# A change to a kernel

A Trainium2 kernel in Tile. Each change is traced through the code before it is run; then its result is given, and at the end why.

## The inputs

From the reference program:

~~~python
D_MODEL = 1024
BATCH = 1
SEQ = 512
DEPTH = 1
CHUNK = 64
HGRN_WIDTH = D_MODEL // 2
CONV_WIDTH = D_MODEL - HGRN_WIDTH
HGRN_EXPAND = 128
HGRN_HEADS = HGRN_WIDTH // HGRN_EXPAND
HGRN_HEAD_V = HGRN_WIDTH // HGRN_HEADS
CONV_KERNEL = 31
IN_COLS = 4 * HGRN_WIDTH + 2 * CONV_WIDTH
N_EXPERTS = 16
N_EXPERT_GROUPS = 4
EXPERTS_PER_GROUP = N_EXPERTS // N_EXPERT_GROUPS
TOP_K = 2
D_EXPERT = D_MODEL // 2
ALPHA = (2 * DEPTH) ** 0.25
BETA = (8 * DEPTH) ** -0.25
EPS = 1e-5
kernel_name = "hybrid_hgrn2_conformer_conv_grouped_moe_deepnorm"
_first_inputs = setup_inputs
_narrow_inputs = setup_inputs
~~~

The reference program's inputs, by name, type and shape:

~~~text
x: float32 [1, 512, 1024]
c: float32 [1, 1024]
ada_w: float32 [1, 1024, 6144]
ada_b: float32 [1, 6144]
w_in: float32 [1, 1024, 3072]
b_in: float32 [1, 3072]
hgrn_lb: float32 [1, 512]
hgrn_norm_w: float32 [1, 128]
conv_w: float32 [1, 31, 512]
conv_b: float32 [1, 512]
conv_ln_g: float32 [1, 512]
conv_ln_b: float32 [1, 512]
w_out: float32 [1, 1024, 1024]
b_out: float32 [1, 1024]
ln1_g: float32 [1, 1024]
ln1_b: float32 [1, 1024]
router_w: float32 [1024, 16]
router_bias: float32 [16]
w_gate: float32 [1, 16, 1024, 512]
w_up: float32 [1, 16, 1024, 512]
w_down: float32 [1, 16, 512, 1024]
ln2_g: float32 [1, 1024]
ln2_b: float32 [1, 1024]
~~~

## The kernel

This version passes the check below. Parts that the changes do not touch are left out, as marked.

~~~python
import math
from contextlib import ExitStack
from types import SimpleNamespace
import concourse.bass as bass
import concourse.tile as tile
from concourse import mybir
F32 = mybir.dt.float32
F32R = mybir.dt.float32r
F16 = mybir.dt.float16
BF16 = mybir.dt.bfloat16
I32 = mybir.dt.int32
AF = mybir.ActivationFunctionType
OP = mybir.AluOpType
AX = mybir.AxisListType
ET = mybir.EngineType
PSUM = bass.MemoryType.PSUM
T = 512
D = 1024
# ... lines 19 to 21 left out
EPS = 1e-5
def bcast_rows(ap, n, parts=128):
    return bass.AP(tensor=ap.tensor, offset=ap.offset, ap=[[0, parts], [1, n]])
def router(nc, tc, K, work, psum, lg_ps):
# ... lines 26 to 48 left out
    v.tensor_reduce(gm, gs, axis=AX.X, op=OP.max)
    eq = work.tile([128, 4, 4], F32, name="eq")
    v.tensor_tensor(eq, gs, gm[:, :, None].to_broadcast([128, 4, 4]), op=OP.is_equal)
    v.tensor_tensor(eq, eq, K.gcode[:, None, :].to_broadcast([128, 4, 4]), op=OP.mult)
    v.tensor_reduce(gm, eq, axis=AX.X, op=OP.max)
    v.tensor_tensor(eq, eq, gm[:, :, None].to_broadcast([128, 4, 4]), op=OP.is_equal)
    v.tensor_tensor(sel, sel, eq.rearrange("p t g -> p (t g)")[:, :, None].to_broadcast([128, 16, 4]), op=OP.mult)
# ... lines 56 to 58 left out
    pc = psum.tile([128, 2, 64], F32, name="pc")
# ... lines 60 to 62 left out
    v.tensor_tensor(code, sel3, K.eidx[:, None, :].to_broadcast([128, 4, 16]), op=OP.mult)
    hi = work.tile([128, 4], F32, name="hi")
    v.tensor_reduce(hi, code, axis=AX.X, op=OP.max)
    sel1 = work.tile([128, 4, 16], F32, name="sel1")
    v.tensor_tensor(sel1, code, hi[:, :, None].to_broadcast([128, 4, 16]), op=OP.is_equal)
# ... lines 68 to 70 left out
    v.tensor_reduce(ws[:, 0, :], wv, axis=AX.X, op=OP.add)
    v.tensor_tensor(wv, sel1, sg, op=OP.mult)
    v.tensor_reduce(ws[:, 1, :], wv, axis=AX.X, op=OP.add)
# ... lines 74 to 76 left out
    v.tensor_tensor(ws[:, 0, :], ws[:, 0, :], ws[:, 1, :], op=OP.subtract)
# ... lines 78 to 86 left out
    v.tensor_tensor(K.cnt, cnt, K.ebase, op=OP.subtract)
    pos = work.tile([128, 4, 16], F32, name="pos")
    v.tensor_tensor(pos, car, pc[:, 0, :].rearrange("p (t e) -> p t e", t=4), op=OP.add)
    slot = work.tile([128, 2, 4], F32, name="slot")
    ps_ = work.tile([128, 4, 16], F32, name="ps_")
    v.tensor_tensor(ps_, sel3, pos, op=OP.mult)
    v.tensor_reduce(slot[:, 0, :], ps_, axis=AX.X, op=OP.add)
    v.tensor_tensor(ps_, sel1, pos, op=OP.mult)
    v.tensor_reduce(slot[:, 1, :], ps_, axis=AX.X, op=OP.add)
    v.tensor_tensor(slot[:, 0, :], slot[:, 0, :], slot[:, 1, :], op=OP.subtract)
    v.tensor_copy(K.slot, slot)
    for n, iot, dst, nc_ in ((32, K.iota32, K.dst32, 256), (64, K.iota64, K.dst64, 128)):
# ... lines 99 to 101 left out
        col = work.tile([128, 2, 4], F32, name="col", bufs=2)
        v.tensor_scalar(loi, K.slot, n - 1, None, op0=OP.bitwise_and)
        v.tensor_copy(lo, loi)
        v.tensor_tensor(col, slot, lo, op=OP.subtract)
        pi = psum.tile([128, nc_], F32, name="pi")
        i = 0
        for k in range(2):
            for t in range(4):
                oh = work.tile([128, 128], F16, name="oh", bufs=3)
                v.tensor_scalar(oh, iot, lo[:, k, t:t + 1], None, op0=OP.is_equal)
                rh = work.tile([128, nc_], F16, name=f"rh{n}", bufs=3)
                v.tensor_scalar(rh, K.iotac[:, 0:256:n // 32], col[:, k, t:t + 1], K.tokc[:, k, t:t + 1],
                                op0=OP.is_equal, op1=OP.mult)
                nc.tensor.matmul(pi, oh, rh, start=i == 0, stop=i == 7)
# ... lines 116 to 119 left out
        if n == 32:
            v.scalar_tensor_tensor(dst, pi, K.qm4, pad, op0=OP.add, op1=OP.add)
            v.tensor_scalar(K.idx, dst, 2047, None, op0=OP.bitwise_and)
        else:
            half = work.tile([128, nc_], F32, name="half")
            v.tensor_scalar(half, pi, 0.5, K.hm2, op0=OP.mult, op1=OP.add)
            v.tensor_tensor(dst, half, pad, op=OP.add)
def ident_const(nc, K, C, W):
    v, g = nc.vector, nc.gpsimd
    io = W.tile([128, 128], I32, name="io")
    g.iota(io, pattern=[[1, 128]], base=0, channel_multiplier=-1)
    K.ident = C.tile([128, 128], F32, name="ident")
    v.tensor_scalar(K.ident, io, 0.0, None, op0=OP.is_equal)
    K.rexp = C.tile([128, 4], F32, name="rexp")
    v.memset(K.rexp, -0.5)
def moe_consts(nc, K, C, W):
    v, g = nc.vector, nc.gpsimd
    io = W.tile([128, 128], I32, name="io")
    g.iota(io, pattern=[[1, 128]], base=0, channel_multiplier=-1)
    K.tri = C.tile([128, 128], BF16, name="tri")
    v.tensor_scalar(K.tri, io, 0.0, None, op0=OP.is_gt)
    K.onesb = C.tile([128, 128], BF16, name="onesb")
    v.memset(K.onesb, 1.0)
    io2 = W.tile([128, 256], I32, name="io2")
    g.iota(io2, pattern=[[32, 256]], base=0, channel_multiplier=0)
    K.iota256 = C.tile([128, 256], F16, name="iota256")
    v.tensor_copy(K.iota256, io2)
    K.iotac = K.iota256
    io6 = W.tile([128, 2, 64], I32, name="io6")
    g.iota(io6, pattern=[[0, 2], [1, 64]], base=0, channel_multiplier=0)
    K.iota64 = C.tile([128, 128], F16, name="iota64")
    v.tensor_copy(K.iota64, io6.rearrange("p a b -> p (a b)"))
    io3 = W.tile([128, 4, 32], I32, name="io3")
    g.iota(io3, pattern=[[0, 4], [1, 32]], base=0, channel_multiplier=0)
    K.iota32 = C.tile([128, 128], F16, name="iota32")
    v.tensor_copy(K.iota32, io3.rearrange("p a b -> p (a b)"))
    io4 = W.tile([128, 2, 4], I32, name="io4")
    g.iota(io4, pattern=[[2048, 2], [512, 4]], base=4, channel_multiplier=4)
    K.tokc = C.tile([128, 2, 4], F32, name="tokc")
    v.tensor_copy(K.tokc, io4)
    io5 = W.tile([128, 1], I32, name="io5")
    g.iota(io5, pattern=[[0, 1]], base=0, channel_multiplier=1)
    K.qm4 = C.tile([128, 1], F32, name="qm4")
    K.hm2 = C.tile([128, 1], F32, name="hm2")
    K.pad32 = C.tile([128, 1], F32, name="pad32")
    K.pad64 = C.tile([128, 1], F32, name="pad64")
# ... lines 166 to 170 left out
    v.tensor_scalar(K.pad32, K.pad32, K.qm4, 4096.0, op0=OP.subtract, op1=OP.add)
    v.tensor_scalar(K.pad64, K.pad64, K.hm2, 2048.0, op0=OP.subtract, op1=OP.add)
    K.gcode = C.tile([128, 4], F32, name="gcode")
    K.rank0 = C.tile([128, 16, 4], F32, name="rank0")
    K.eidx = C.tile([128, 16], F32, name="eidx")
    K.ebase = C.tile([128, 16], F32, name="ebase")
# ... lines 177 to 182 left out
    K.rbias = C.tile([128, 16], F32, name="rbias")
    K.wk = C.tile([128, 2, 4], F32, name="wk")
    K.slot = C.tile([128, 2, 4], I32, name="slot_i")
    K.cnt = C.tile([128, 16], I32, name="cnt_i")
def moe_tables(K, C):
    K.idx = C.tile([128, 256], I32, name="idx_i")
    K.dst32 = C.tile([128, 256], I32, name="dst32")
    K.dst64 = C.tile([128, 128], I32, name="dst64")
    K.g2q = C.tile([128, 256], F32, name="g2q")
    K.g2h = C.tile([128, 512], F32, name="g2h")
def moe_loads(nc, K, wp, w_gate, w_up, w_down):
    def load(e):
        gu, dn = [], []
        for k in range(8):
# ... lines 197 to 199 left out
            gu.append(w)
        for f in range(4):
            w = wp.tile([128, 1024], F32, name="wt")
            nc.sync.dma_start(w, w_down[e, f * 128:(f + 1) * 128, :])
            dn.append(w)
        return gu, dn
    return load
def moe(nc, tc, K, work, psum, wload, wpre, u2d, ysd):
    v, g, s, pe = nc.vector, nc.gpsimd, nc.scalar, nc.tensor
    u2q = u2d.rearrange("t (q c) -> (t q) c", q=4)
    W = dict(wpre)
    XE = [work.tile([128, 256], F32, name=f"xe{i}", bufs=1) for i in range(4)]
    HB = [work.tile([128, 256], F32, name=f"hb{i}", bufs=1) for i in range(4)]
    def gather(e, b):
        xg = work.tile([128, 256], F32, name="xg", bufs=6) if b < 2 else XE[b % 4]
        c = e * 16 + b
        g.indirect_dma_start(out=xg, out_offset=None, in_=u2q,
                             in_offset=bass.IndirectOffsetOnAxis(ap=K.idx[:, c:c + 1], axis=0))
        return xg
    def gu(e, b, xgs, hb):
# ... lines 220 to 223 left out
        pt = psum.tile([128, 2, 4, m], F32, name="pt", bufs=2)
        for i, xg in enumerate(xgs):
            for c in range(2):
                pe.transpose(pt[:, c, :, 32 * i:32 * i + 32], xg[:, c * 128:(c + 1) * 128], K.ident)
        xT = work.tile([128, 2, 4, m], F32, name="xT", bufs=2)
        v.tensor_copy(xT, pt)
        pg = psum.tile([128, 2, cw], F32, name="pg", bufs=2)
# ... lines 231 to 236 left out
        sl = work.tile([128, cw], F32, name="sl", bufs=2)
        s.activation(sl, pg[:, 0, :], AF.Silu)
        h = HB[hb][:, :cw]
        v.tensor_tensor(h, pg[:, 1, :], sl, op=OP.mult)
        return e, b, n, hb
    def dn(e, b, n, hb):
# ... lines 243 to 246 left out
        ph = psum.tile([128, n, 128], F32, name="ph", bufs=2)
        for c in range(n):
            pe.transpose(ph[:, c, :], h[:, c * 128:(c + 1) * 128], K.ident)
        hT = work.tile([128, n, 128], F32, name="hT", bufs=2)
        v.tensor_copy(hT, ph)
        dw = 1024 // nt
        po = psum.tile([128, dw], F32, name="po", bufs=2)
        wd = W[e][1]
        for f in range(4):
            j, c = divmod(f, n)
            for q in range(nt):
                pe.matmul(po[m * q:m * q + m, :], hT[:, c, j * m:j * m + m], wd[f][:, dw * q:dw * q + dw],
                          start=f == 0, stop=f == 3)
        o = work.tile([128, dw], F32, name="o", bufs=2)
        v.tensor_tensor(o, po, K.g2q if n == 1 else K.g2h, op=OP.mult)
        dst, c = (K.dst32, e * 16 + b) if n == 1 else (K.dst64, e * 8 + b // 2)
        g.indirect_dma_start(out=ysd.rearrange("r (q c) -> (r q) c", c=dw),
                             out_offset=bass.IndirectOffsetOnAxis(ap=dst[:, c:c + 1], axis=0), in_=o, in_offset=None)
    engines = (ET.PE, ET.Activation, ET.DVE, ET.Pool)
    def extras(e, first, second):
        n_e = nc.values_load(K.cnt[0:1, e:e + 1], engines=engines, min_val=0, max_val=512)
        def level(b, prev, xgs):
            hb = next(i for i in (0, 1) if i != prev[3])
# ... lines 270 to 276 left out
            if nx is None:
# ... lines 278 to 299 left out
def layer_stats(nc, K, work, z, n, tag):
    v = nc.vector
    st = work.tile([128, n // 512, 6], F32, name=tag + "st", bufs=2)
    for i in range(n // 512):
        v.bn_stats(st[:, i, :], z[:, i * 512:(i + 1) * 512])
    mv = work.tile([128, 3], F32, name=tag + "mv", bufs=2)
    v.bn_aggr(mv[:, 0:2], st.rearrange("p a b -> p (a b)"))
    v.tensor_scalar(mv[:, 1:2], mv[:, 1:2], EPS, None, op0=OP.add)
    nc.gpsimd.tensor_tensor(mv[:, 2:3], mv[:, 1:2], K.rexp[:, 0:1], op=OP.pow)
    return mv[:, 0:1], mv[:, 2:3]
def tail(nc, tc, K, work, ysd, out):
    v, g = nc.vector, nc.gpsimd
    rows = []
    for k in range(2):
        for t in range(4):
            r = work.tile([128, 1024], F32, name=f"r{k}", bufs=2)
            nc.sync.dma_start(r, ysd[k * 512 + t * 128:k * 512 + (t + 1) * 128, :])
            rows.append(r)
    for t in range(4):
        z = K.x1a[:, t, :]
        v.scalar_tensor_tensor(z, rows[t], K.wk[:, 0, t:t + 1], z, op0=OP.mult, op1=OP.add)
    for t in range(4):
        z = K.x1a[:, t, :]
        v.scalar_tensor_tensor(z, rows[4 + t], K.wk[:, 1, t:t + 1], z, op0=OP.mult, op1=OP.add)
        mean, rstd = layer_stats(nc, K, work, z, 1024, "f")
        y = work.tile([128, 1024], F32, name="yo", bufs=2)
        v.scalar_tensor_tensor(y, z, mean, K.ln2g, op0=OP.subtract, op1=OP.mult)
        v.scalar_tensor_tensor(y, y, rstd, K.ln2b, op0=OP.mult, op1=OP.add)
        nc.sync.dma_start(out[t * 128:(t + 1) * 128, :], y)
NCH = 8
Q4 = 11
# ... lines 331 to 345 stand in the diff
    cw = W.tile([31, 512], F32, name="cw")
    nc.gpsimd.dma_start(cw, I["conv_w"][0])
# ... lines 348 to 358 stand in the diff
    v.tensor_copy(K.convw.rearrange("p m j -> p (m j)"), pw[:, :124])
    K.nbf = C.tile([128, 4], F32, name="nbf")
    v.tensor_scalar(K.nbf, K.cols[:, 4:8], -1.0, None, op0=OP.mult)
class Views:
    def __init__(self, alloc):
        self.alloc = alloc
    def tile(self, shape, dt, name):
        n = math.prod(shape[1:])
        t = self.alloc()[:shape[0], :n]
        if dt != F32:
            t = t.bitcast(dt)
        if len(shape) == 3:
            t = t.rearrange("p (a b) -> p a b", a=shape[1])
        return t
# ... lines 373 to 382 stand in the diff
        return A.tile([128, 512], F32, name="t2", bufs=T2)
    def q4():
        return A.tile([128, 1024], F32, name="q4", bufs=Q4)
    def q4pair():
        a = [q4() for _ in range(2)]
        return [a[i // 2][:, (i % 2) * 512:(i % 2 + 1) * 512] for i in range(4)]
    def w4():
        return A.tile([128, 1024], F32, name="w4", bufs=W4)
    V = Views(t2)
    CV = Views(lambda: A.tile([128, 512], F32, name="cv", bufs=4))
    crow = V.tile([8, 128], F32, "crow")
    s.dma_start(crow, I["c"].rearrange("o (r c) -> (o r) c", c=128))
    X = K.X
    U = A.tile([128, 16, 512], F32R, name="U")
    ab = I["ada_b"]
    x_t = I["x"].rearrange("(t p) d -> t p d", p=128)
    xns = []
    for t in range(4):
        xt = q4()
        nc.sync.dma_start(xt, x_t[t])
        xns.append(xt)
    def ada_load(part, i, ring):
        k, c0 = i // 2, part * 2048 + (i % 2) * 1024
        w = ring()
        nc.sync.dma_start(w, I["ada_w"][k * 128:(k + 1) * 128, c0:c0 + 1024])
        return w
    def ada_mul(pa, i, w):
        for jj in range(2):
            j = (i % 2) * 2 + jj
            pe.matmul(pa[32 * j:32 * j + 32, :], condr[:, i // 2, :], w[:, jj * 512:(jj + 1) * 512],
                      start=i < 2, stop=i >= 14)
    def ada_bias(part, b_):
        g.dma_start(b_, bass.AP(tensor=ab.tensor, offset=ab.offset + part * 2048, ap=[[512, 4], [0, 32], [1, 512]]))
        return b_
    early = [ada_load(0, i, q4 if i < 7 else w4) for i in range(11)]
    ident_const(nc, K, K.C, V)
    pc = ms()
    pe.transpose(pc[:, :8], crow, K.ident[:8, :8])
    cond = A.tile([128, 8], F32, name="cond")
    s.activation(cond, pc[:, :8], AF.Sigmoid)
    v.tensor_tensor(cond, cond, pc[:, :8], op=OP.mult)
    condr = A.tile([128, 8, 32], F32, name="condr")
    v.tensor_copy(condr, cond[:, :, None].to_broadcast([128, 8, 32]))
    rows, cw = load_smalls(nc, K, CV, I)
    bias1 = ada_bias(0, A.tile([128, 512], F32, name="cv", bufs=4))
    pa = ms()
    for i in range(4):
        ada_mul(pa, i, early[i])
    st = [layer_stats(nc, K, A, xns[0], 1024, "x")]
    for t in range(4):
        if t < 3:
            st.append(layer_stats(nc, K, A, xns[t + 1], 1024, "x"))
        mean, rstd = st[t]
        v.tensor_scalar(xns[t], xns[t], mean, rstd, op0=OP.subtract, op1=OP.mult)
    for k in range(8):
        p = pj()
        for t in range(4):
            pe.transpose(p[:, t * 128:(t + 1) * 128], xns[t][:, k * 128:(k + 1) * 128], K.ident)
        s.activation(X[:, k, :], p, AF.Copy)
        if k < 7:
            ada_mul(pa, 4 + k, early[4 + k])
    for i in range(11, 16):
        early.append(ada_load(0, i, q4 if i < 15 else w4))
    turn_smalls(nc, K, K.C, psum, rows, cw)
    moe_consts(nc, K, K.C, V)
    mix_consts(nc, K, K.C, V)
    for i in range(11, 16):
        ada_mul(pa, i, early[i])
    mrow = t2()
    v.tensor_tensor(mrow, pa, bias1, op=OP.add)
    pm = ms()
    for c in range(4):
        pe.transpose(pm[:, c * 128:(c + 1) * 128], mrow[:, c * 128:(c + 1) * 128], K.ident)
    mcol = A.tile([128, 4, 4], F32, name="mcol")
    v.tensor_copy(mcol, pm.rearrange("p (c j r) -> p c j r", c=4, j=4)[:, :, :, 0])
    v.tensor_scalar(mcol[:, :, 2:4], mcol[:, :, 2:4], 1.0, None, op0=OP.add)
    def modulated(k):
        sh, sc = mcol[:, k % 4, k // 4:k // 4 + 1], mcol[:, k % 4, 2 + k // 4:3 + k // 4]
        s.activation(U[:, k, :], X[:, k, :], AF.Identity, bias=sh, scale=sc)
        v.tensor_scalar(X[:, k, :], X[:, k, :], sc, sh, op0=OP.mult, op1=OP.add)
        v.tensor_tensor(U[:, 8 + k, :], X[:, k, :], U[:, k, :].bitcast(F32), op=OP.subtract)
    w_in, w_out = I["w_in"], I["w_out"]
    srcs = [w_in[st * 256:(st + 1) * 256, gi * 512:(gi + 1) * 512] for gi in (4, 5, 1, 0, 2, 3) for st in range(4)]
    srcs += [w_out[st * 256:(st + 1) * 256, n * 512:(n + 1) * 512] for n in range(2) for st in range(4)]
    raws, parts = {}, {}
    ahead = [26]
    def fetch(i):
        if i < ahead[0] and i not in raws:
            raws[i] = w4().rearrange("p (k n) -> p k n", k=2)
            nc.sync.dma_start(raws[i], srcs[i].rearrange("(k p) n -> p k n", p=128))
    def split(i, eng=None):
        if i < len(srcs) and i not in parts:
            fetch(i)
            if i == 31:
                H, L = (A.tile([128, 1024], F32, name="w4", bufs=W4).bitcast(F32R).rearrange("p (k n) -> p k n", k=2)
                        for _ in range(2))
            else:
                H = A.tile([128, 2, 512], F32R, name="wH", bufs=WB)
                L = A.tile([128, 2, 512], F32R, name="wL", bufs=WB)
            s.activation(H, raws[i], AF.Copy)
            (eng or g).tensor_tensor(L, raws[i], H.bitcast(F32), op=OP.subtract)
            parts[i] = H, L
    def step(i, out, channel_major):
# ... lines 486 to 495 stand in the diff
                    prods = ((U[:, k, sl], H[:, kk, :]), (U[:, k, sl], L[:, kk, :]), (U[:, 8 + k, sl], H[:, kk, :]))
# ... lines 497 to 513 stand in the diff
    split(0)
    modulated(0)
    modulated(1)
    split(1)
    for k in range(2, 8):
        modulated(k)
    ap_ = A.tile([128, 4, 542], F32, name="apad")
    g.memset(ap_[:, :, 0:30], 0.0)
    ca = []
    for m, p in enumerate(project(0, True)):
        t_ = A.tile([128, 512], F32, name="cv", bufs=4)
        s.activation(t_, p, AF.Identity, bias=col(K, "b_in", 16 + m))
        ca.append(t_)
    for m, p in enumerate(project(1, True)):
        sgm = t2()
# ... lines 529 to 535 stand in the diff
    part = [A.tile([128, 512], F32, name="cpart", bufs=4) for _ in range(4)]
    nd = 31 - NACT
    def conv_act(m, j):
        def f():
            pr = part[m] if j == nd else t2()
# ... lines 541 to 546 stand in the diff
            w = K.convw[:, m, j:j + 1]
            if j == 0:
                v.tensor_scalar(acc[m], ap_[:, m, 0:512], w, col(K, "conv_b", m), op0=OP.mult, op1=OP.add)
# ... lines 550 to 579 stand in the diff
        v.scalar_tensor_tensor(q_[h], pq[h], col(K, "b_in", h), sgm, op0=OP.add, op1=OP.mult)
    dec = A.tile([128, 4, NCH], F32, name="dec")
    ext = A.tile([128, 4, 2, NCH], F32, name="ext")
    def decays(h):
        b = bs[h]
        bf = b.rearrange("p c i -> p (c i)")
        nc.sync.dma_start(spill[0, h], bf)
        nc.sync.dma_start(spill[1, h], q_[h])
        nc.sync.dma_start(spill[2, h], kk_[h])
# ... lines 589 to 626 stand in the diff
                          for x in (p, q_[h], SC[h], K.cmask4))
        for t in range(4):
            sl = slice(t * 128, (t + 1) * 128)
            pe.matmul(p5[:, t, :, 1, :], kk_[h][:, sl], q5[:, t, :, 1, :], start=True, stop=True)
            for c in range(2):
                r = t * 128 + c * 64
                pe.matmul(p[64 * c:64 * c + 32, r:r + 32], kk_[h][:, r:r + 32], q_[h][:, r:r + 32], start=True, stop=True)
        for c in range(2):
            v.copy_predicated(m5[:, :, c, 1, :], c5[:, :, c, 1, :], p5[:, :, c, 1, :])
# ... lines 636 to 687 stand in the diff
                      skip_group_check=True)
            for i in range(2):
                c = 2 * t + i
# ... lines 691 to 706 stand in the diff
                                   so[t][:, h * 128:(h + 1) * 128], op0=OP.mult, op1=OP.mult)
        return ha
    def turn(h, ha):
# ... lines 710 to 777 stand in the diff
        ga, be = col(K, "conv_ln_g", m), col(K, "conv_ln_b", m)
# ... lines 779 to 785 stand in the diff
    nc.sync.dma_start(xz, I["x"].rearrange("(t p) d -> p t d", p=128))
    bc = {}
    for nm, src in (("bo", I["b_out"]), ("g1", modd[0:2, :]), ("sh2", modd[2:4, :]), ("sc2", modd[4:6, :]),
# ... lines 789 to 842 stand in the diff
        sl = slice(t * 128, (t + 1) * 128)
        for k in range(8):
            H, L = parts[28 + k // 2]
# ... lines 846 to 851 stand in the diff
            norm2(t - 1)
        if t >= 2:
            logits(t - 2)
    norm2(3)
    logits(2)
    logits(3)
def general(nc, tc, K, A, ms, bad, spill, SC, t2):
    v, g, s, pe = nc.vector, nc.gpsimd, nc.scalar, nc.tensor
    flag = nc.values_load(bad[0:1, 0:1], engines=(ET.PE, ET.Activation, ET.DVE, ET.Pool), min_val=0, max_val=1)
    with tc.If(flag > 0):
        for h in range(4):
            v.memset(SC[h], 0.0)
        for h in range(4):
            bqk = []
            for i in range(3):
                t_ = t2()
                g.dma_start(t_, spill[i, h])
                bqk.append(t_)
            b, q, k = bqk
            for lv in range(7):
                x_ = t2()
                if lv:
# ... lines 874 to 876 left out
                    mid = bv[:, :, 0, n - 1:n].to_broadcast([128, nb, n])
                    v.tensor_tensor(xv[:, :, 1, :], bv[:, :, 1, :], mid, op=OP.subtract)
                    v.tensor_tensor(xv[:, :, 0, :], mid, bv[:, :, 0, :], op=OP.subtract)
                    s.activation(x_, x_, AF.Exp)
                    v.tensor_tensor(xv[:, :, 1, :], xv[:, :, 1, :], qv[:, :, 1, :], op=OP.mult)
                    v.tensor_tensor(xv[:, :, 0, :], xv[:, :, 0, :], kv[:, :, 0, :], op=OP.mult)
                    left = right = x_
                else:
                    left, right = k, q
                p = ms()
                for t in range(4):
                    sl = slice(t * 128, (t + 1) * 128)
                    pe.matmul(p[:, sl], left[:, sl], right[:, sl], start=True, stop=True)
                v.copy_predicated(SC[h].rearrange("p (t j) -> p t j", t=4), K.lmask[:, lv, None, :].to_broadcast([128, 4, 128]),
                                  p.rearrange("p (t j) -> p t j", t=4))
# ... lines 892 to 898 stand in the diff
    v.memset(K.smask.rearrange("p (c i) -> p c i", i=64)[:, :, 0:1], 0.0)
    st = W.tile([128, 3, 128], I32, name="st")
    g.iota(st[:, 0, :], pattern=[[0, 128]], base=0, channel_multiplier=1)
    g.iota(st[:, 1, :], pattern=[[1, 128]], base=0, channel_multiplier=0)
    v.tensor_tensor(st[:, 2, :], st[:, 0, :], st[:, 1, :], op=OP.bitwise_xor)
    lt = W.tile([128, 128], F32, name="lt")
    v.tensor_tensor(lt, st[:, 0, :], st[:, 1, :], op=OP.is_lt)
    K.lmask = C.tile([128, 7, 128], mybir.dt.uint8, name="lmask")
    K.cmask = W.tile([128, 128], F32, name="cmask")
    sh = W.tile([128, 128], I32, name="sh")
    v.tensor_scalar(K.lmask[:, 0, :], st[:, 2, :], 0.0, None, op0=OP.is_equal)
    v.tensor_copy(K.cmask, K.lmask[:, 0, :])
    for lv in range(1, 7):
        v.tensor_scalar(sh, st[:, 2, :], lv - 1, None, op0=OP.logical_shift_right)
        v.scalar_tensor_tensor(K.lmask[:, lv, :], sh, 1.0, lt, op0=OP.is_equal, op1=OP.mult)
        v.tensor_tensor(K.cmask, K.cmask, K.lmask[:, lv, :], op=OP.max)
    K.cmask4 = C.tile([128, 512], mybir.dt.uint8, name="cmask4")
    v.tensor_copy(K.cmask4.rearrange("p (t j) -> p t j", t=4), K.cmask[:, None, :].to_broadcast([128, 4, 128]))
def hybrid(tc, ctx, I, out):
    nc = tc.nc
    K = SimpleNamespace()
    modd = nc.dram_tensor("modd", (8, 512), F32, kind="Internal").ap()
    spill = nc.dram_tensor("spill", (3, 4, 128, 512), F32, kind="Internal").ap()
    u2d = nc.dram_tensor("u2d", (T, D), F32, kind="Internal").ap()
    ysd = nc.dram_tensor("ysd", (2 * T + 64, D), F32, kind="Internal").ap()
    C = ctx.enter_context(tc.tile_pool(name="C", bufs=1))
    K.C = C
    K.X = C.tile([128, 8, 512], F32, name="X")
    with tc.tile_pool(name="ps", bufs=1, space=PSUM) as ps:
        with tc.tile_pool(name="A", bufs=1) as A, tc.manual_schedule():
            mixer(nc, tc, K, I, ps, A, modd, spill, u2d)
    K.x1a = K.X.rearrange("p (t a) n -> p t (a n)", t=4)
    with tc.tile_pool(name="tb", bufs=1) as tb, tc.tile_pool(name="wp", bufs=36) as wp:
        moe_tables(K, tb)
        nc.gpsimd.dma_start(K.g2q, bass.AP(tensor=modd.tensor, offset=modd.offset + 6 * 512, ap=[[256, 4], [0, 32], [1, 256]]))
        nc.gpsimd.dma_start(K.g2h, bass.AP(tensor=modd.tensor, offset=modd.offset + 6 * 512, ap=[[512, 2], [0, 64], [1, 512]]))
        load = moe_loads(nc, K, wp, I["w_gate"][0], I["w_up"][0], I["w_down"][0])
        pre = {0: load(0), 1: load(1)}
        with tc.tile_pool(name="rp", bufs=1, space=PSUM) as rp, tc.tile_pool(name="rw", bufs=1) as rw:
            router(nc, tc, K, rw, rp, [K.lg[:, t, :] for t in range(4)])
        with tc.tile_pool(name="mp", bufs=1, space=PSUM) as mp, tc.tile_pool(name="mw", bufs=1) as mw:
            moe(nc, tc, K, mw, mp, load, pre, u2d, ysd)
    with tc.tile_pool(name="tw", bufs=1) as tw:
        K.ln2g = tw.tile([128, D], F32, name="ln2g")
        K.ln2b = tw.tile([128, D], F32, name="ln2b")
        nc.scalar.dma_start(K.ln2g, bcast_rows(I["ln2_g"], D))
        nc.scalar.dma_start(K.ln2b, bcast_rows(I["ln2_b"], D))
        tail(nc, tc, K, tw, ysd, out)
_INS = ["x", "c", "ada_w", "ada_b", "w_in", "b_in", "hgrn_norm_w", "conv_w", "conv_b", "conv_ln_g", "conv_ln_b",
        "w_out", "b_out", "ln1_g", "ln1_b", "router_w", "router_bias", "w_gate", "w_up", "w_down", "ln2_g", "ln2_b"]
def kernel(**inputs):
    import numpy as _np
    import concourse.bacc as _bacc
    from concourse.bass_utils import run_bass_kernel_spmd as _run
    nc = _bacc.Bacc("TRN2", target_bir_lowering=False, num_devices=1)
    arrays, I = {}, {}
    for name in _INS:
        a = _np.ascontiguousarray(inputs[name])
        arrays[f"in_{name}_dram"] = a
        I[name] = nc.dram_tensor(f"in_{name}_dram", a.shape, mybir.dt.from_np(a.dtype), kind="ExternalInput").ap()
    for name in ("x", "ada_w", "w_in", "w_out"):
        I[name] = I[name][0]
    out = nc.dram_tensor("out_0_dram", (1, T, D), F32, kind="ExternalOutput").ap()
    with tile.TileContext(nc) as tc:
        with ExitStack() as ctx:
            hybrid(tc, ctx, I, out[0])
    r = _run(nc, [arrays], core_ids=[0])
    return r.results[0]["out_0_dram"]
~~~

## The check

Each version is built for the chip and then run in the instruction-level simulator with its race detector on. The run must end, and the outputs must be finite and agree with the reference within bounds. A version can fail by a data race, a semaphore race, a deadlock, NaN or inf, wrong values, a read of memory that it has not written, or a refusal by the build. The simulator fills memory that was never written with NaN and refuses most reads of bytes that still belong to an earlier tile. Tile gives a tile its slot at its first write; tiles of one tag take their slots in the order in which the code first writes them, while other ready work may be reordered; a deadlock over slots is found when the kernel is built.

## Change 1, to the kernel above

~~~diff
--- before.py
+++ after.py
@@ -331,15 +331,14 @@
 T2 = 8
 W4 = 4
 WB = 3
-NACT = 8
-SB = 4
+NACT = 9
 LIM = 80.0
 def load_smalls(nc, K, W, I):
     rows = W.tile([128, 128], F32, name="rows")
     nc.vector.memset(rows, 0.0)
     r = 0
     K.c0 = {}
-    for nm, n in (("b_in", 24), ("conv_b", 4), ("conv_ln_g", 4), ("conv_ln_b", 4)):
+    for nm, n in (("b_in", 24), ("conv_b", 4), ("conv_ln_g", 4), ("conv_ln_b", 4), ("hgrn_norm_w", 1)):
         nc.gpsimd.dma_start(rows[r:r + n, :], I[nm].rearrange("o (r c) -> (o r) c", c=128))
         K.c0[nm] = r
         r += n
@@ -348,11 +347,11 @@
     return rows, cw
 def turn_smalls(nc, K, C, psum, rows, cw):
     v = nc.vector
-    pt = psum.tile([128, 512], F32, name="ms", bufs=4)
+    pt = psum.tile([128, 512], F32, name="ms", bufs=3)
     nc.tensor.transpose(pt[:, :128], rows, K.ident)
     K.cols = C.tile([128, 64], F32, name="cols")
     v.tensor_copy(K.cols, pt[:, :64])
-    pw = psum.tile([128, 512], F32, name="ms", bufs=4)
+    pw = psum.tile([128, 512], F32, name="ms", bufs=3)
     for m in range(4):
         nc.tensor.transpose(pw[:, m * 31:(m + 1) * 31], cw[:, m * 128:(m + 1) * 128], K.ident[:31, :31])
     K.convw = C.tile([128, 4, 31], F32, name="convw")
@@ -373,10 +372,23 @@
 def col(K, nm, i):
     c = K.c0[nm] + i
     return K.cols[:, c:c + 1]
+class Load:
+    def __init__(self, eng, base, per):
+        self.eng, self.base, self.per, self.at = eng, base, per, 0.0
+    def __getattr__(self, name):
+        f = getattr(self.eng, name)
+        def call(out, *a, **k):
+            n = math.prod(out.shape[1:])
+            self.at += 1.0 if "dma" in name else self.base + self.per * n
+            return f(out, *a, **k)
+        return call
 def mixer(nc, tc, K, I, psum, A, modd, spill, u2d):
-    v, g, s, pe = nc.vector, nc.gpsimd, nc.scalar, nc.tensor
+    v, g, s = Load(nc.vector, 0.1, 0.001), Load(nc.gpsimd, 0.1, 0.0022), Load(nc.scalar, 0.2, 0.0008)
+    pe = Load(nc.tensor, 0.0, 0.00042)
     def ms():
-        return psum.tile([128, 512], F32, name="ms", bufs=4)
+        return psum.tile([128, 512], F32, name="ms", bufs=3)
+    def pa_():
+        return psum.tile([128, 512], F32, name="pa", bufs=1)
     def pj():
         return psum.tile([128, 512], F32, name="pj", bufs=4)
     def t2():
@@ -486,10 +498,10 @@
         split(i + 2)
         fetch(i + 4)
         H, L = parts[i]
-        for kk in range(2):
-            k = (i % 4) * 2 + kk
-            for m in range(4):
-                sl = slice(m * 128, (m + 1) * 128)
+        for m in range(4):
+            sl = slice(m * 128, (m + 1) * 128)
+            for kk in range(2):
+                k = (i % 4) * 2 + kk
                 if channel_major:
                     prods = ((H[:, kk, sl], U[:, k, :]), (H[:, kk, sl], U[:, 8 + k, :]), (L[:, kk, sl], U[:, k, :]))
                 else:
@@ -497,17 +509,20 @@
                 for j, (x, y) in enumerate(prods):
                     pe.matmul(out[m], x, y, start=k == 0 and j == 0, stop=k == 7 and j == 2)
     dve, act = [], []
-    def fill(nd, na):
-        for q, n in ((dve, nd), (act, na)):
-            for _ in range(min(n, len(q))):
-                q.pop(0)()
-    def project(gi, channel_major, between=None, nd=0, na=0):
+    def fill(all_=False):
+        for e in (v, s, g):
+            e.at = max(e.at, pe.at - 8.0)
+        while dve and (all_ or v.at < pe.at):
+            dve.pop(0)()
+        while act and (all_ or (s.at < pe.at and g.at < pe.at)):
+            act.pop(0)()
+    def project(gi, channel_major, between=None):
         out = [pj() for _ in range(4)]
         for st in range(4):
             step(gi * 4 + st, out, channel_major)
             if between:
                 between(st)
-            fill(nd, na)
+            fill()
         return out
     for i in range(4):
         fetch(i)
@@ -529,7 +544,6 @@
         s.activation(sgm, p, AF.Sigmoid, bias=col(K, "b_in", 20 + m))
         v.tensor_tensor(ap_[:, m, 30:542], ca[m], sgm, op=OP.mult)
     b = I["b_in"]
-    g.dma_start(K.nw, bcast_rows(I["hgrn_norm_w"], 128))
     g.dma_start(K.bvo, bass.AP(tensor=b.tensor, offset=b.offset + 1024, ap=[[0, 128], [512, 2], [1, 512]]))
     g.dma_start(K.rbias, bcast_rows(I["router_bias"], 16))
     acc = [A.tile([128, 512], F32, name="cv", bufs=4) for _ in range(4)]
@@ -541,6 +555,7 @@
             s.activation(pr, ap_[:, m, j:j + 512], AF.Copy, scale=K.convw[:, m, j:j + 1])
             if j > nd:
                 g.tensor_tensor(part[m], part[m], pr, op=OP.add)
+        f.m = m
         return f
     def conv_dve(m, j):
         def f():
@@ -550,30 +565,39 @@
             else:
                 v.scalar_tensor_tensor(acc[m], ap_[:, m, j:j + 512], w, acc[m], op0=OP.mult, op1=OP.add)
         return f
+    def conv_sum(m):
+        def f():
+            while act and act[0].m <= m:
+                act.pop(0)()
+            v.tensor_tensor(acc[m], acc[m], part[m], op=OP.add)
+        return f
     for m in range(4):
-        dve += [conv_dve(m, j) for j in range(nd)]
+        dve += [conv_dve(m, j) for j in range(nd)] + [conv_sum(m)]
         act += [conv_act(m, j) for j in range(nd, 31)]
     kk_ = q4pair()
     q_ = q4pair()
     bs = []
-    pf = project(2, True, nd=6, na=2)
+    pf = project(2, True)
+    fa = []
     for h in range(4):
         s.activation(kk_[h], pf[h], AF.Sigmoid, bias=K.nbf[:, h:h + 1], scale=-1.0)
-    fa = []
-    for h in range(4):
         a_ = t2()
         s.activation(a_, pf[h], AF.Abs, bias=col(K, "b_in", 4 + h))
         f_ = A.tile([128, NCH, 64], F32, name="bb", bufs=4).rearrange("p c i -> p (c i)")
         v.tensor_scalar(f_, pf[h], col(K, "b_in", 4 + h), 0.0, op0=OP.add, op1=OP.min)
         fa.append((a_, f_))
     def logs(h):
-        a_, f_ = fa[h]
-        s.activation(a_, a_, AF.Exp, scale=-1.0)
-        s.activation(a_, a_, AF.Ln, bias=1.0)
-        v.tensor_tensor(a_, f_, a_, op=OP.subtract)
-        v.tensor_tensor_scan(f_, K.smask, a_, 0.0, op0=OP.mult, op1=OP.add)
-        bs.append(f_.rearrange("p (c i) -> p c i", c=NCH))
-    pq = project(3, True, between=logs, nd=5, na=2)
+        if h:
+            return
+        for a_, f_ in fa:
+            s.activation(a_, a_, AF.Exp, scale=-1.0)
+        for a_, f_ in fa:
+            s.activation(a_, a_, AF.Ln, bias=1.0)
+        for a_, f_ in fa:
+            v.tensor_tensor(a_, f_, a_, op=OP.subtract)
+            v.tensor_tensor_scan(f_, K.smask, a_, 0.0, op0=OP.mult, op1=OP.add)
+            bs.append(f_.rearrange("p (c i) -> p c i", c=NCH))
+    pq = project(3, True, between=logs)
     for h in range(4):
         sgm = t2()
         s.activation(sgm, pq[h], AF.Sigmoid, bias=col(K, "b_in", h))
@@ -589,38 +613,63 @@
         df = t2()
         d = df.rearrange("p (c i) -> p c i", c=NCH)
         v.tensor_tensor(d, b, b[:, :, 31:32].to_broadcast([128, NCH, 64]), op=OP.subtract)
+        e2f = t2()
+        v.tensor_tensor(e2f.rearrange("p (c i) -> p c i", c=NCH), b[:, :, 63:64].to_broadcast([128, NCH, 64]), b,
+                        op=OP.subtract)
         v.tensor_copy(ext[:, h, 0, :], d[:, :, 0])
         v.tensor_scalar(ext[:, h, 1, :], d[:, :, 63], -1.0, None, op0=OP.mult)
-        ef = t2()
-        s.activation(ef, bf, AF.Exp)
         e3 = t2()
         s.activation(e3, df, AF.Exp)
         s.activation(df, df, AF.Exp, scale=-1.0)
-        e2f = t2()
-        v.tensor_tensor(e2f.rearrange("p (c i) -> p c i", c=NCH), b[:, :, 63:64].to_broadcast([128, NCH, 64]), b,
-                        op=OP.subtract)
         s.activation(e2f, e2f, AF.Exp)
+        ef = t2()
+        s.activation(ef, bf, AF.Exp)
         g.tensor_tensor(X[:, h, :], q_[h], ef, op=OP.mult)
+        g.tensor_tensor(X[:, 4 + h, :], kk_[h], e2f, op=OP.mult)
         v.tensor_copy(dec[:, h, :], ef.rearrange("p (c i) -> p c i", c=NCH)[:, :, 63])
-        g.tensor_tensor(X[:, 4 + h, :], kk_[h], e2f, op=OP.mult)
         v.tensor_tensor(q_[h], q_[h], e3, op=OP.mult)
         v.tensor_tensor(kk_[h], kk_[h], df, op=OP.mult)
+    def ada_rest(i):
+        pa = pa_()
+        w = [ada_load(i + 1, j, w4) for j in range(3)]
+        b_ = ada_bias(i + 1, t2())
+        for j in range(16):
+            if j + 3 < 16:
+                w.append(ada_load(i + 1, j + 3, w4))
+            ada_mul(pa, j, w[j])
+            yield
+        mr = t2()
+        v.tensor_tensor(mr, pa, b_, op=OP.add)
+        if i == 1:
+            v.tensor_scalar(mr[0:64], mr[0:64], 1.0, None, op0=OP.add)
+        for j in range(4):
+            g.dma_start(modd[i * 4 + j:i * 4 + j + 1, :], mr[32 * j:32 * j + 1, :])
+        rows2.append(mr)
+        yield
+    rows2 = []
+    def ada_chain():
+        for i in range(2):
+            yield from ada_rest(i)
+    adas = ada_chain()
+    def more_ada(n):
+        for _ in range(n):
+            next(adas, None)
     vt = q4pair()
-    pv = project(4, False, between=decays, nd=4, na=2)
+    pv = project(4, False, between=decays)
     for t, p in enumerate(pv):
         v.tensor_tensor(vt[t], p, K.bvo[:, 0, :], op=OP.add)
     exm = A.tile([128, 1], F32, name="exm")
-    v.tensor_reduce(exm, ext.rearrange("p a b c -> p (a b c)"), axis=AX.X, op=OP.max)
     exr = A.tile([1, 1], F32, name="exr")
     bad = A.tile([1, 1], I32, name="bad")
     def check():
+        v.tensor_reduce(exm, ext.rearrange("p a b c -> p (a b c)"), axis=AX.X, op=OP.max)
         px = ms()
         pe.transpose(px[0:1, 0:128], exm, K.ident)
         v.tensor_reduce(exr, px[0:1, 0:128], axis=AX.X, op=OP.max)
         v.tensor_scalar(bad, exr, LIM, None, op0=OP.is_gt)
     SC = q4pair()
     for h in range(4):
-        v.memset(SC[h], 0.0)
+        g.memset(SC[h], 0.0)
     def scores(h):
         p = ms()
         p5, q5, m5, c5 = (x.rearrange("p (t c u i) -> p t c u i", c=2, u=2, i=32)
@@ -636,52 +685,48 @@
             rows = slice(64 * c, 64 * c + 32)
             v.copy_predicated(m5[rows, :, c, 0, :], c5[rows, :, c, 0, :], p5[rows, :, c, 0, :])
     SS = {}
-    def states(h):
+    def heads(h):
         pk = ms()
         for t in range(4):
             sl = slice(t * 128, (t + 1) * 128)
             pe.transpose(pk[:, sl], X[:, 4 + h, sl], K.ident)
         kT = t2()
         s.activation(kT, pk, AF.Copy)
-        return kT
-    def states2(h, kT):
-        S = A.tile([128, 7, 128], F32, name="S", bufs=SB)
-        pu = None
+        scores(h)
+        if h == 0:
+            check()
+        S = A.tile([128, 7, 128], F32, name="S", bufs=4)
+        pu = [ms(), ms()]
+        us = []
         for c in range(7):
-            if c % 4 == 0:
-                pu = ms()
             t, r = c // 2, (c % 2) * 64
-            u_ = pu[:, (c % 4) * 128:(c % 4 + 1) * 128]
-            pe.matmul(u_, kT[r:r + 64, t * 128:(t + 1) * 128], vt[t][r:r + 64, h * 128:(h + 1) * 128],
+            us.append(pu[c // 4][:, (c % 4) * 128:(c % 4 + 1) * 128])
+            pe.matmul(us[c], kT[r:r + 64, t * 128:(t + 1) * 128], vt[t][r:r + 64, h * 128:(h + 1) * 128],
                       start=True, stop=True)
-            if c == 0:
-                v.tensor_copy(S[:, 0, :], u_)
-            else:
-                v.scalar_tensor_tensor(S[:, c, :], S[:, c - 1, :], dec[:, h, c:c + 1], u_, op0=OP.mult, op1=OP.add)
+        v.tensor_copy(S[:, 0, :], us[0])
+        for c in range(1, 7):
+            v.scalar_tensor_tensor(S[:, c, :], S[:, c - 1, :], dec[:, h, c:c + 1], us[c], op0=OP.mult, op1=OP.add)
         SS[h] = S
-    kTs = {}
-    def heads(st):
-        kTs[st] = states(st)
-        scores(st)
-        if st == 0:
-            check()
-        states2(st, kTs[st])
-    po = project(5, False, between=heads, nd=1, na=2)
+    po = project(5, False, between=heads)
     so = q4pair()
     for t, p in enumerate(po):
         v.tensor_tensor(so[t], p, K.bvo[:, 1, :], op=OP.add)
         sgm = t2()
         s.activation(sgm, so[t], AF.Sigmoid)
         g.tensor_tensor(so[t], so[t], sgm, op=OP.mult)
-        g.tensor_tensor(so[t].rearrange("p (h j) -> p h j", h=4), so[t].rearrange("p (h j) -> p h j", h=4),
-                        K.nw[:, None, :].to_broadcast([128, 4, 128]), op=OP.mult)
+    more_ada(4)
+    fill()
     general(nc, tc, K, A, ms, bad, spill, SC, t2)
-    def put_h(i, p):
-        s.activation(U[:, i, :], p, AF.Copy)
-        v.tensor_tensor(U[:, 8 + i, :], p, U[:, i, :].bitcast(F32), op=OP.subtract)
+    def put_h(i, p, gain=None):
+        if gain is None:
+            s.activation(U[:, i, :], p, AF.Copy)
+            v.tensor_tensor(U[:, 8 + i, :], p, U[:, i, :].bitcast(F32), op=OP.subtract)
+        else:
+            s.activation(U[:, i, :], p, AF.Copy, scale=gain)
+            v.scalar_tensor_tensor(U[:, 8 + i, :], p, gain, U[:, i, :].bitcast(F32), op0=OP.mult, op1=OP.subtract)
     def outputs(h):
         S = SS[h]
-        p = ms()
+        p = pj()
         for t in range(4):
             sl = slice(t * 128, (t + 1) * 128)
             pe.matmul(p[:, sl], SC[h][:, sl], vt[t][:, h * 128:(h + 1) * 128], start=True, stop=False,
@@ -691,16 +736,15 @@
                 if c:
                     pe.matmul(p[64 * i:64 * i + 64, sl], X[:, h, c * 64:(c + 1) * 64], S[:, c - 1, :],
                               start=False, stop=i == 1, skip_group_check=True)
-        return p
-    def rms(h, p):
         sq = t2()
         s.activation(sq, p, AF.Square)
-        r_ = A.tile([128, 2, 4], F32, name="rr", bufs=2)
+        r_ = A.tile([128, 2, 4], F32, name="rr", bufs=3)
         v.tensor_reduce(r_[:, 0, :], sq.rearrange("p (t j) -> p t j", t=4), axis=AX.X, op=OP.add)
         v.tensor_scalar(r_[:, 0, :], r_[:, 0, :], 1.0 / 128, EPS, op0=OP.mult, op1=OP.add)
         g.tensor_tensor(r_[:, 1, :], r_[:, 0, :], K.rexp, op=OP.pow)
-        return r_
-    def gated(h, p, r_):
+        return p, r_
+    def gated(h):
+        p, r_ = ph[h]
         ha = t2().rearrange("p (t j) -> p t j", t=4)
         for t in range(4):
             v.scalar_tensor_tensor(ha[:, t, :], p[:, t * 128:(t + 1) * 128], r_[:, 1, t:t + 1],
@@ -710,68 +754,43 @@
         pt = ms()
         for t in range(4):
             pe.transpose(pt[:, t * 128:(t + 1) * 128], ha[:, t, :], K.ident)
-        return pt
-    def ada_rest(i):
-        pa = pj()
-        w = [ada_load(i + 1, j, w4) for j in range(3)]
-        b_ = ada_bias(i + 1, t2())
-        for j in range(16):
-            if j + 3 < 16:
-                w.append(ada_load(i + 1, j + 3, w4))
-            ada_mul(pa, j, w[j])
-            yield
-        mr = t2()
-        v.tensor_tensor(mr, pa, b_, op=OP.add)
-        for j in range(4):
-            g.dma_start(modd[i * 4 + j:i * 4 + j + 1, :], mr[32 * j:32 * j + 1, :])
-        yield
-    def ada_chain():
-        for i in range(2):
-            yield from ada_rest(i)
-    adas = ada_chain()
-    def more_ada(n):
-        for _ in range(n):
-            next(adas, None)
-    ph, rh, hh = {}, {}, {}
-    for h in range(4):
-        ph[h] = outputs(h)
-        rh[h] = rms(h, ph[h])
-        fill(6, 3)
-        more_ada(3)
-        if h:
-            hh[h - 1] = gated(h - 1, ph[h - 1], rh[h - 1])
-            pt = turn(h - 1, hh[h - 1])
-            more_ada(2)
-            put_h(h - 1, pt)
-    hh[3] = gated(3, ph[3], rh[3])
-    more_ada(4)
-    put_h(3, turn(3, hh[3]))
-    fill(200, 200)
-    for m in range(4):
-        v.tensor_tensor(acc[m], acc[m], part[m], op=OP.add)
+        put_h(h, pt, col(K, "hgrn_norm_w", 0))
+    ph = {}
+    ph[0] = outputs(0)
+    more_ada(3)
+    ph[1] = outputs(1)
+    ha = gated(0)
+    more_ada(3)
+    for h in range(1, 4):
+        turn(h - 1, ha)
+        if h < 3:
+            ph[h + 1] = outputs(h + 1)
+        ha = gated(h)
+        fill()
+        more_ada(4)
+    turn(3, ha)
+    fill(True)
     more_ada(100)
     cn = []
     cmv = A.tile([128, 4, 8], F32, name="cmv")
+    ahead[0] = len(srcs)
+    fetch(26)
+    fetch(27)
     for t in range(4):
-        p = ms()
+        p = ms() if t else pa_()
         for m in range(4):
             pe.transpose(p[:, m * 128:(m + 1) * 128], acc[m][:, t * 128:(t + 1) * 128], K.ident)
         mv = cmv[:, t, :]
-        st = mv[:, 2:8]
-        v.bn_stats(st, p)
-        v.bn_aggr(mv[:, 0:2], st)
-        v.tensor_scalar(mv[:, 1:2], mv[:, 1:2], EPS, None, op0=OP.add)
-        g.tensor_tensor(mv[:, 2:3], mv[:, 1:2], K.rexp[:, 0:1], op=OP.pow)
-        cn.append((p, mv))
+        v.bn_stats(mv[:, 2:8], p)
+        v.bn_aggr(mv[:, 0:2], mv[:, 2:8])
+        cn.append(p)
+    v.tensor_scalar(cmv[:, :, 1], cmv[:, :, 1], EPS, None, op0=OP.add)
+    g.tensor_tensor(cmv[:, :, 2], cmv[:, :, 1], K.rexp, op=OP.pow)
     for t in range(4):
-        p, mv = cn[t]
         c_ = t2()
-        v.tensor_scalar(c_, p, mv[:, 0:1], mv[:, 2:3], op0=OP.subtract, op1=OP.mult)
+        v.tensor_scalar(c_, cn[t], cmv[:, t, 0:1], cmv[:, t, 2:3], op0=OP.subtract, op1=OP.mult)
         cn[t] = c_
-    ahead[0] = len(srcs)
-    fetch(26)
-    fetch(27)
-    for m in range(4):
+    def conv_out(m):
         p = ms()
         for t in range(4):
             pe.transpose(p[:, t * 128:(t + 1) * 128], cn[t][:, m * 128:(m + 1) * 128], K.ident)
@@ -779,7 +798,7 @@
         sgm = t2()
         s.activation(sgm, p, AF.Sigmoid, bias=be, scale=ga)
         l_ = t2()
-        v.tensor_scalar(l_, p, ga, be, op0=OP.mult, op1=OP.add)
+        s.activation(l_, p, AF.Identity, bias=be, scale=ga)
         v.tensor_tensor(l_, l_, sgm, op=OP.mult)
         put_h(4 + m, l_)
     xz = X.rearrange("p (t a) n -> p t (a n)", t=4)
@@ -789,54 +808,89 @@
                     ("l1g", I["ln1_g"]), ("l1b", I["ln1_b"])):
         bc[nm] = q4()
         g.dma_start(bc[nm], bcast_rows(src, 1024))
+    late = A.tile([128, 7, 128], F32, name="S", bufs=4)
+    rw, rws = (late[:, i, :].rearrange("p (k e) -> p k e", k=8) for i in range(2))
+    g.dma_start(rw, I["router_w"].rearrange("(k p) e -> p k e", p=128))
+    out = [pj() for _ in range(4)]
+    step(24, out, False)
+    conv_out(0)
+    conv_out(1)
+    step(25, out, False)
+    conv_out(2)
+    conv_out(3)
+    step(26, out, False)
     g.tensor_tensor(bc["bo"], bc["bo"], bc["g1"], op=OP.mult)
-    g.tensor_scalar(bc["sc2"], bc["sc2"], 1.0, 0.0, op0=OP.add, op1=OP.add)
     for t in range(4):
         v.scalar_tensor_tensor(xz[:, t, :], xz[:, t, :], ALPHA, bc["bo"], op0=OP.mult, op1=OP.add)
+    pm = ms()
+    mod2 = late[:, 2, 0:32].rearrange("p (i c j) -> p i c j", i=2, c=4)
+    for i in range(2):
+        for c in range(4):
+            pe.transpose(pm[:, c * 128:(c + 1) * 128], rows2[i][:, c * 128:(c + 1) * 128], K.ident)
+        v.tensor_copy(mod2[:, i], pm.rearrange("p (c j r) -> p c j r", c=4, j=4)[:, :, :, 0])
+        pm = ms()
+    shr = t2()
+    for k in range(8):
+        v.tensor_scalar(rws[:, k, :], rw[:, k, :], mod2[:, 1, k % 4, k // 4:k // 4 + 1], None, op0=OP.mult)
+    step(27, out, False)
+    for hf in range(2):
+        v.tensor_copy(shr.rearrange("p (c r) -> p c r", c=4), mod2[:, 0, :, 2 + hf:3 + hf].to_broadcast([128, 4, 128]))
+        for c in range(4):
+            k = hf * 4 + c
+            pe.matmul(pm[:, :16], shr[:, c * 128:(c + 1) * 128], rw[:, k, :], start=k == 0, stop=k == 7)
+    lg0 = A.tile([128, 16], F32, name="lg0")
+    v.tensor_copy(lg0, pm[:, :16])
+    zst = A.tile([128, 4, 2, 6], F32, name="zst4")
     def residual(t, n, p, eng):
         ns = slice(n * 512, (n + 1) * 512)
         y = t2()
         v.tensor_tensor(y, p, bc["g1"][:, ns], op=OP.mult)
         eng.tensor_tensor(xz[:, t, ns], xz[:, t, ns], y, op=OP.add)
-    rw = A.tile([128, 8, 16], F32, name="rw")
-    g.dma_start(rw, I["router_w"].rearrange("(k p) e -> p k e", p=128))
-    p0 = project(6, False)
     for t in range(4):
-        residual(t, 0, p0[t], g)
+        residual(t, 0, out[t], g)
     split(30)
     split(31)
+    def stats(t):
+        mv = A.tile([128, 3], F32, name="zmv", bufs=4)
+        v.bn_aggr(mv[:, 0:2], zst[:, t].rearrange("p a b -> p (a b)"))
+        v.tensor_scalar(mv[:, 1:2], mv[:, 1:2], EPS, None, op0=OP.add)
+        g.tensor_tensor(mv[:, 2:3], mv[:, 1:2], K.rexp[:, 0:1], op=OP.pow)
+        return mv[:, 0:1], mv[:, 2:3]
     zt = {}
     def norm1(t):
         z = xz[:, t, :]
-        mean, rstd = layer_stats(nc, K, A, z, 1024, "z")
-        norm(t, z, z, mean, rstd, bc["l1g"], bc["l1b"])
-    def norm(t, dst, src, mean, rstd, gain, shift):
-        v.scalar_tensor_tensor(dst, src, mean, gain, op0=OP.subtract, op1=OP.mult)
+        v.bn_stats(zst[:, t, 1, :], z[:, 512:1024])
+        mean, rstd = stats(t)
+        v.scalar_tensor_tensor(z, z, mean, bc["l1g"], op0=OP.subtract, op1=OP.mult)
         if t >= 2:
-            v.scalar_tensor_tensor(dst, dst, rstd, shift, op0=OP.mult, op1=OP.add)
+            v.scalar_tensor_tensor(z, z, rstd, bc["l1b"], op0=OP.mult, op1=OP.add)
         else:
-            s.activation(dst, dst, AF.Copy, scale=rstd)
-            g.tensor_tensor(dst, dst, shift, op=OP.add)
+            s.activation(z, z, AF.Copy, scale=rstd)
+            g.tensor_tensor(z, z, bc["l1b"], op=OP.add)
     def norm2(t):
         z = xz[:, t, :]
-        mean, rstd = layer_stats(nc, K, A, z, 1024, "z")
-        u2 = q4()
-        norm(t, u2, z, mean, rstd, bc["sc2"], bc["sh2"])
-        nc.sync.dma_start(u2d[t * 128:(t + 1) * 128, :], u2)
-        zt[t] = u2
+        for i in range(2):
+            v.bn_stats(zst[:, t, i, :], z[:, i * 512:(i + 1) * 512])
+        mean, rstd = stats(t)
+        n2 = q4()
+        v.tensor_scalar(n2, z, mean, rstd, op0=OP.subtract, op1=OP.mult)
+        zt[t] = n2
     def logits(t):
-        u2 = zt[t]
+        n2 = zt[t]
         uT = q4().rearrange("p (k j) -> p k j", k=8)
         for hf in range(2):
             p = ms()
             for k in range(4):
                 kk = hf * 4 + k
-                pe.transpose(p[:, k * 128:(k + 1) * 128], u2[:, kk * 128:(kk + 1) * 128], K.ident)
+                pe.transpose(p[:, k * 128:(k + 1) * 128], n2[:, kk * 128:(kk + 1) * 128], K.ident)
             s.activation(uT[:, hf * 4:hf * 4 + 4, :], p.rearrange("p (k j) -> p k j", k=4), AF.Copy)
         pl = ms()
         for k in range(8):
-            pe.matmul(pl[:, :16], uT[:, k, :], rw[:, k, :], start=k == 0, stop=k == 7)
-        v.tensor_copy(K.lg[:, t, :], pl[:, :16])
+            pe.matmul(pl[:, :16], uT[:, k, :], rws[:, k, :], start=k == 0, stop=k == 7)
+        v.tensor_tensor(K.lg[:, t, :], pl[:, :16], lg0, op=OP.add)
+        g.tensor_tensor(n2, n2, bc["sc2"], op=OP.mult)
+        g.tensor_tensor(n2, n2, bc["sh2"], op=OP.add)
+        nc.sync.dma_start(u2d[t * 128:(t + 1) * 128, :], n2)
         s.activation(xz[:, t, :], xz[:, t, :], AF.Copy, scale=ALPHA)
     for t in range(4):
         p = pj()
@@ -846,6 +900,9 @@
             for j, (x, y) in enumerate(((U[:, k, sl], H[:, k % 2, :]), (U[:, k, sl], L[:, k % 2, :]),
                                         (U[:, 8 + k, sl], H[:, k % 2, :]))):
                 pe.matmul(p, x, y, start=k == 0 and j == 0, stop=k == 7 and j == 2)
+        if t == 0:
+            for i in range(4):
+                v.bn_stats(zst[:, i, 0, :], xz[:, i, 0:512])
         residual(t, 1, p, v)
         norm1(t)
         if t >= 1:
@@ -892,7 +949,6 @@
 def mix_consts(nc, K, C, W):
     v, g = nc.vector, nc.gpsimd
     K.bvo = C.tile([128, 2, 512], F32, name="bvo")
-    K.nw = C.tile([128, 128], F32, name="nw")
     K.lg = C.tile([128, 4, 16], F32, name="lg")
     K.smask = C.tile([128, 512], BF16, name="smask")
     v.memset(K.smask, 1.0)
~~~

### Trace

1. Hunks in order.
- `NACT` 8→9, so `nd` = 22; `SB` removed; `hgrn_norm_w` joins `rows` as row 36.
- PSUM tag `ms` 4→3 bufs; new tag `pa`, 1 buf; `Load` wraps the four engines.
- `step`: m and kk loops swapped; `fill` paced by `.at`.
- `K.nw` load removed; `conv_sum` queued on `dve`.
- `pf` loop merged; `logs` runs all heads at st 0.
- `decays` reordered (`t2` tiles); `ada_rest` moved up, uses `pa_()`, adds 1 to `mr[0:64]`, keeps `mr` in `rows2`.
- `check` takes the `exm` reduce; `SC` memset moves to GpSimd.
- `heads`: `pu = [ms(), ms()]`, seven matmuls first, then the `S` chain.
- `put_h` gains `gain`; `outputs` moves to `pj`; `rr` bufs 3.
- Conv norm: `ms() if t else pa_()`, batched `cmv`; `conv_out`.
- `late` (tag `S`) holds `rw`, `rws`, `mod2`; steps 24–27 inline; `lg0`, `zst`.
- `norm1`, `norm2`, `logits` reworked; `K.nw` tile removed.

2. PSUM space. `ms` 3 + `pa` 1 + `pj` 4 = 8 tiles of 512 fp32, one bank each, 8 banks. It fits exactly.

3. `Load.call(out, *a, **k)` needs a positional first operand with `.shape`. Every printed call in `mixer` passes `out` first. The helpers `layer_stats`, `general` and `load_smalls` use `nc` directly, so they are untouched.

4. `step` flags. For `out[m]` at i%4 = 0: kk 0 gives k = 0, and j = 0 carries `start`. At i%4 = 3, kk 1 gives k = 7, and j = 2 carries `stop`. Each `out[m]` owns a bank, so the swap leaves every sum intact.

5. Conv queues. `conv_sum(m)` drains `act` while `act[0].m <= m`, so `part[m]` has taps 22..30 before the add. `acc[m]` has taps 0..21 from earlier `dve` entries. `fill(True)` empties both queues before the transposes of `acc`.

6. Gain. `turn` transposes `ha[:, t, :]` (tokens × j), so `pt` has j on partitions. Row 36 of `rows` becomes column 36 of `K.cols`, inside the 64 copied. A per-partition `scale` equals the old broadcast over j.

7. `heads`, `ms` ring at h = 0: `pk` is released after the `kT` copy; `scores` takes `p`, `check` takes `px`, then `pu[0]` and `pu[1]`. Each earlier tile's readers precede the next first write, except that `pu[0]` is read only after `pu[1]` is first written; `pk` and `p` are released by then, so three slots suffice.

8. `heads`, the matmuls by hand, with `r = (c % 2) * 64`:
- c = 0: `kT[0:64, 0:128]`, `vt[0][0:64]`, into `pu[0][:, 0:128]`.
- c = 1: `kT[64:128, 0:128]`, `vt[0][64:128]`, into `pu[0][:, 128:256]`.
- c = 2: rows 0:64 into `pu[0][:, 256:384]`; c = 3: rows 64:128 into `pu[0][:, 384:512]`.
- c = 4, 5, 6: rows 0, 64, 0 into `pu[1]`, columns 0, 128, 256.

All outputs span partitions 0–127. The Trainium skill, "TensorE: Matmul & The Clock Gate", says the row tile comes from the operands' start partition and that matmuls on different row groups run concurrently. So c = 0 and c = 1 are different row tiles writing one bank on the same quadrants.

9. What ordered them before? In the old `states2`, each matmul was followed by a VectorE read of `u_` from the same `pu` tile: `v.tensor_copy(S[:, 0, :], u_)`, then the `scalar_tensor_tensor`. Tile serializes same-bank accesses of two engines within a tile. Within one `pu` tile, matmul c+1 therefore waited for the read of c, which waited for matmul c to complete. The new code moves all reads after the loop, and that chain of waits goes with them. Between two TensorE instructions Tile gives queue order only, which does not cover different row tiles.

10. Does another line separate them? Nothing stands between the `pe.matmul` calls but `us.append`. Both operands `kT` and `vt[0]` are ready before c = 0, so c = 1 has no later wait. The Trainium skill, "PSUM — Partial Sum Buffer", states that different row tiles cannot access one bank at the same time, that software must synchronize them, and that such writes raise the collision error. In-order start and end do not prevent overlap. This is an unordered pair of writes to one PSUM bank, first at h = 0, c = 0 against c = 1.

11. The `start=True` flags there clear only written-bits. Every matmul is its own group on its own columns, so data survives and the values are not the issue.

12. `t2` ring (8 slots) and `rows2`. `more_ada` calls before `fill(True)` total 4+3+3+12 = 22, and `ada_rest(0)` writes `mr0` on call 17, at the end of h = 2 (calls 15–18). It stays live until the `pm` transposes after `step(26)`. Later `t2` tiles: `b_` of part 2, `ha` of head 3, `mr1`, four `c_`, two per `conv_out`, plus pending `conv_act` tiles. Peak inside `conv_out`: `mr0`, `mr1`, four `cn`, `sgm`, `l_` = 8. That fits if any free slot is taken from the pool. Under strict rotation `mr0`'s slot would be needed before its reader and the build would report a deadlock. `manual_schedule` is not explained by the printed lines, so the verdict does not rest on it.

13. `pa` tag. `ada_rest(1)` writes its `pa` after `mr0` has read the first. The conv `pa_()` follows `more_ada(100)`. The three `ms` tiles for t = 1..3 are read by the `c_` loop before `conv_out` asks for another.

14. `late` is the fifth `S` tile of four slots; `SS[0]` was last read in `outputs(0)`, earlier. `rw` is written by DMA and `rws` by eight `tensor_scalar`. `mod2[:, i]` is written for both i before `rws` and `shr` read it.

15. Router algebra. Part 1 chunks are g1, g1, sh2, sh2 and part 2 begins sc2, sc2, matching `modd[0:2]`, `[2:4]`, `[4:6]`. `mr[0:64]` holds the two sc2 chunks and gains 1 before the `modd` stores. `mod2[:, 1, k%4, k//4]` is 1+sc2 for d = k·128+p, and `mod2[:, 0, c, 2+hf]` is sh2. Logits become n2·`rws` + `lg0`, the same sum as before.

16. `zst`. Half 0 of all four t is taken at t = 0, after `residual(t, 0, ...)`. Half 1 is taken in `norm1` after `residual(t, 1, ...)`. `norm2` rewrites both halves before its `stats`. In `cmv`, column 2 is overwritten only after `bn_aggr` has read 2:8.

17. SBUF. Removed are `nw` (512 B), `rw` (512 B) and the two `zst` buffers; added are `zst4` (192 B), `lg0` (64 B), two more `zmv` buffers and one `rr` buffer. The net is no growth.

18. Weighing. Values, flags and first writes hold up in steps 4–7 and 13–16. The `t2` pressure of step 12 is a possible build-time deadlock, but the printed count fits exactly. The alternating row tiles in `heads` lose their only ordering on every schedule and for every head. The forecast is a PSUM bank conflict between the c = 0 and c = 1 matmuls into `pu[0]`, reported as a data race.

Verdict before the run: it fails with a data race (chance of passing: 14 in 100).

### Result

The version deadlocked.

~~~text
DeadlockException: Deadlock detected!
Tile w4_2137 (needed by I-2138, InstDMACopy from kernel.py::419) is waiting for a slot of tag 'w4' (without tag= or offset=, a tile's tag is its name) of pool 'A' (bufs=4); all of that tag's slots are held by w4_1745, w4_1749, w4_1753, w4_2133.
Tile t2_1775 (needed by I-1770, BassTileConditionalBlock from kernel.py::918) is waiting for a slot of tag 't2' (without tag= or offset=, a tile's tag is its name) of pool 'A' (bufs=8); only 1 of that tag's slots is held (by t2_1739), but this control-flow block can't start until as many are free as its body uses.
If the tiles on a line above must be live at the same time, raise bufs= for their tag or give some of them another tag.
  line 1018, in kernel: with tile.TileContext(nc) as tc:
~~~

## Trying a fix

The `t2` line names the fault. `t2_1739` is `b_`, drawn by `ada_rest(0)` in `more_ada(4)`, which the change put before `general`. Its reader, the add into `mr`, comes on call 17, behind the `tc.If`. The block I-1770 needs more than the seven free `t2` slots, so it cannot start. The `w4` line follows: four calls loaded w[0..6] and multiplied w[0..3]; `w4_1745`, `w4_1749` and `w4_1753` are w[4..6], `w4_2133` is w[7]. Their matmuls stand behind the block, so `w4_2137` gets no slot.

A repair must keep `b_` out of `t2`. Tag `bb` has four slots of equal size, last read in `decays`; it costs no space.

Separately, step 10's row-tile hazard remains: give each parity of c its own `pu` bank.

~~~diff
--- before.py
+++ after.py
@@ -633,5 +633,5 @@
         pa = pa_()
         w = [ada_load(i + 1, j, w4) for j in range(3)]
-        b_ = ada_bias(i + 1, t2())
+        b_ = ada_bias(i + 1, A.tile([128, 512], F32, name="bb", bufs=4))
         for j in range(16):
             if j + 3 < 16:
@@ -701,5 +701,5 @@
         for c in range(7):
             t, r = c // 2, (c % 2) * 64
-            us.append(pu[c // 4][:, (c % 4) * 128:(c % 4 + 1) * 128])
+            us.append(pu[c % 2][:, t * 128:(t + 1) * 128])
             pe.matmul(us[c], kT[r:r + 64, t * 128:(t + 1) * 128], vt[t][r:r + 64, h * 128:(h + 1) * 128],
                       start=True, stop=True)
~~~

No `t2` tile now lives across the block, so it can start, and the matmuls behind it free `w4`. Two `b_` tiles fit the four `bb` slots. Even c fills four column blocks of `pu[0]`, odd c three of `pu[1]`, one row tile per bank. The remaining risk is `t2` in `conv_out`: `mr0`, `mr1`, four `cn`, `sgm` and `l_` make exactly eight. That fits if any free slot is taken; the rewritten router sums could still miss the bounds. Chance of passing: 77 in 100.

The patched version passed the check.

The pass confirms that keeping `b_` out of `t2` lets the block start, so the patch cures the deadlock. `more_ada(4)` stays ahead of `general`, and nothing of the change is given up. The parity line in `heads` was not tested alone, so its need is not proven by a run; the patched version was not run on a chip. With `mr = t2()`, `conv_out` fills all eight slots and leaves none spare. The sentence that a repair must keep `b_` out of `t2` is too strict: calling `more_ada(4)` after `general` would also keep `b_` from living across the block. That was not run.

## Why change 1 failed

The rule comes from the message: a control-flow block starts only when enough slots of a tag are free for the tiles that its body first writes. The printed body writes 3 + 6 `t2` tiles per head, 36 in all, though only `b`, `q`, `k` and `x_` are live together. The number of slots that the block asks for is the builder's count and is not printed; it is more than seven, since seven were free. Before the change `more_ada` was first called after `general`, and `b_` did not span the block.

On a chip. The build stops while the instructions are being ordered, so no program exists and nothing reaches a chip.

The trace in hindsight. Step 1 went from `heads` to "`put_h` gains `gain`" and left out the `more_ada(4)` added between them, ahead of `general`. Step 12 counted those calls in "4+3+3+12 = 22", a correct sum, but followed `mr0` and the peak in `conv_out`. It named only "`b_` of part 2" and did not ask what is live at `tc.If(flag > 0)`. The printed code shows `t2` passed into `general` and `t2()` called inside the block.

Step 18 therefore ranked a simulator fault first, though the build fails earlier. Its "the printed count fits exactly" holds for `conv_out` but leaves out the demand of the block.

The conflict of steps 8 to 10 was not run. The Trainium skill, "PSUM — Partial Sum Buffer", supports it: different row tiles must not access one bank together. The patched version does not have it in `heads`, since `pu[c % 2]` gives each row tile its own tile.

To carry over. When a change moves work ahead of a `tc.If` block, list every tile written before the block and read after it, and check whether the body allocates from the same tag. Here one such tile stopped a block whose body cycles through more tiles than the tag has slots.
